# A change to a kernel

A Trainium2 kernel in Tile for eight cores. Each change is traced through the code before it is run; then its result is given, and at the end why.

## The inputs

From the reference program:

~~~python
D_MODEL = 1024
BATCH = 1
SEQ = 512
DEPTH = 2
CHUNK = 64
HEAD_DIM = 64
RET_HEADS = 6
SB_HEADS = 6
GLA_HEADS = 4
RET_W = RET_HEADS * HEAD_DIM
SB_W = SB_HEADS * HEAD_DIM
GLA_W = GLA_HEADS * HEAD_DIM
GLA_GATE_RANK = 16
GLA_TAU = 16.0
D_FF = 2816
FFN_CONV = 3
SB_BLOCK = 128
ROPE_BASE = 10000.0
EPS = 1e-6
IN_COLS = 4 * RET_W + 3 * SB_W + 4 * GLA_W + GLA_GATE_RANK
kernel_name = "hybrid_retention_stickbreak_gla_convffn"
_drawn_inputs = setup_float32
def setup_float32(seed: int = 0) -> dict:
    key = jax.random.key(0)
    ks = jax.random.split(key, 20)
    f32 = jnp.float32
    nrm = lambda k, shape, sc: jax.random.normal(k, shape, f32) * sc
    L, D = DEPTH, D_MODEL
    return {
        "x": nrm(ks[0], (BATCH, SEQ, D), 1.0),
        "c": nrm(ks[1], (BATCH, D), 1.0),
        "ada_w": nrm(ks[2], (L, D, 6 * D), 0.5 * D ** -0.5),
        "ada_b": nrm(ks[3], (L, 6 * D), 0.02),
        "pre_mix_g": 1.0 + nrm(ks[4], (L, D), 0.05),
        "post_mix_g": 1.0 + nrm(ks[5], (L, D), 0.05),
        "w_in": nrm(ks[6], (L, D, IN_COLS), D ** -0.5),
        "gla_w2": nrm(ks[7], (L, GLA_GATE_RANK, GLA_W), GLA_GATE_RANK ** -0.5),
        "gla_b": nrm(ks[8], (L, GLA_W), 0.1),
        "ret_norm_g": 1.0 + nrm(ks[9], (L, RET_W), 0.05),
        "gla_norm_g": 1.0 + nrm(ks[10], (L, GLA_W), 0.05),
        "w_out": nrm(ks[11], (L, D, D), D ** -0.5),
        "pre_ffn_g": 1.0 + nrm(ks[12], (L, D), 0.05),
        "post_ffn_g": 1.0 + nrm(ks[13], (L, D), 0.05),
        "w_up": nrm(ks[14], (L, D, 2 * D_FF), D ** -0.5),
        "conv_w": nrm(ks[15], (L, FFN_CONV, D_FF), FFN_CONV ** -0.5),
        "conv_b": nrm(ks[16], (L, D_FF), 0.02),
        "w_down": nrm(ks[17], (L, D_FF, D), D_FF ** -0.5),
    }
def setup_float32(seed=0):
    import zlib
    import numpy as np
    out = dict(_drawn_inputs(seed))
    spreads = {}
    factors = {'gla_b': 6.36,
     'ret_norm_g': 4.789,
     'gla_norm_g': 5.187,
     'post_ffn_g': 2.82,
     'conv_b': 7.504}
    for name, (base, spread) in spreads.items():
        noise = np.random.default_rng([zlib.crc32(name.encode()), seed]).standard_normal(out[name].shape)
        drawn = base * np.exp(spread * noise) if base else spread * noise
        out[name] = __import__('jax').numpy.asarray(drawn.astype(out[name].dtype))
    for name, factor in factors.items():
        out[name] = (out[name] * factor).astype(out[name].dtype)
    return out
def setup_inputs():
    return {k: jnp.asarray(v).astype(jnp.bfloat16) for k, v in setup_float32(0).items()}
~~~

## The kernel

This version passes the check below. Parts that the changes do not touch are left out, as marked.

~~~python
import numpy as np
import ml_dtypes
from contextlib import ExitStack
import concourse.bass as bass
from concourse import mybir
BF = mybir.dt.bfloat16
F32 = mybir.dt.float32
AF = mybir.ActivationFunctionType
OP = mybir.AluOpType
AX = mybir.AxisListType
G8 = [list(range(8))]
EPS = 1e-6
BIG = float(2.0 ** 60)
CORES = ("core_a", "core_b", "hbm")
NLE = "natural_log_exp_and_others"
def input_shard_spec():
    return {
        "conv_w": (None, None, CORES),
        "conv_b": (None, CORES),
    }
def _bf(a):
    return np.ascontiguousarray(a).astype(ml_dtypes.bfloat16)
def _tables():
    cos = np.ones((8, 128, 512), np.float32)
    sin = np.zeros((8, 128, 512), np.float32)
    fl = np.zeros((8, 128, 12), np.float32)
# ... lines 27 to 30 left out
    for r in range(8):
        if r < 6:
            cos[r, 0:32], cos[r, 32:64] = c, c
            sin[r, 0:32], sin[r, 32:64] = s, -s
            fl[r, 0:64, 1] = np.log1p(-(2.0 ** (-5.0 - r)))
            fl[r, :, 2] = -1.0 / 64
            fl[r, :, 3] = 1.0
            fl[r, 64:, 3] = 0.125
            fl[r, :, 7] = 1.0
# ... lines 40 to 45 left out
        else:
            fl[r, :, 0] = -1.0 / 16
            fl[r, :, 3] = 1.0
            fl[r, :, 4] = 1.0
            fl[r, :, 6] = 1.0
# ... lines 51 to 59 left out
    same = (i[:, None] // 64) == (i[None, :] // 64)
    mats = np.zeros((128, 5, 128), np.float32)
# ... lines 62 to 67 left out
    wide = np.zeros((128, 3, 512), np.float32)
    wide[:, 0, 0:256] = np.tile((i[:, None] % 64) <= j[None, :], (1, 4))
    wide[:, 0, 256:512] = np.tile((i[:, None] % 64) > j[None, :], (1, 4))
    wide[:, 1] = np.tile(np.where(i[:, None] >= i[None, :], -30000.0, 0.0), (1, 4))
# ... lines 72 to 77 left out
def kernel(tc, ins, outs):
    with tc.manual_schedule(engines={mybir.EngineType.Activation, mybir.EngineType.DVE, mybir.EngineType.PE,
                                     mybir.EngineType.SP}):
        _body(tc, ins, outs)
def _body(tc, ins, outs):
# ... lines 83 to 94 left out
    with ExitStack() as es:
        cp = es.enter_context(tc.sbuf_pool(name="const", bufs=1))
        wp = es.enter_context(tc.sbuf_pool(name="wts", bufs=1))
        sp = es.enter_context(tc.sbuf_pool(name="work", bufs=1))
        pp = es.enter_context(tc.psum_pool(name="ps", bufs=6))
        pw = es.enter_context(tc.psum_pool(name="psw", bufs=1))
        dp = es.enter_context(tc.tile_pool(name="dr", bufs=1, space=bass.MemoryType.DRAM))
        xf = wp.tile([128, 4, 1024], BF, name="xf", tag="wd0")
        xsq = wp.tile([128, 2, 1024], BF, name="xsq", tag="wd1")
        mats = cp.tile([128, 5, 128], BF, name="mats")
        for i in range(4):
            sy.dma_start(out=xf[:, i, :], in_=ins["x"][0, 128 * i:128 * i + 128, :])
            if i == 0:
                smalls = cp.tile([96, 128], BF, name="smalls")
# ... lines 109 to 115 left out
        Y = sy.snap(((pid + 2) // 8) * pid * 64)
# ... lines 117 to 122 left out
        def ps(name, dt=F32, shape=None):
            return pp.tile(shape or [128, 512], dt, name=name, tag="b")
        def wb(name, shape=None):
            return sp.tile(shape or [128, 512], BF, name=name, tag="b", bufs=18)
        def wf(name, shape=None):
            return sp.tile(shape or [128, 512], F32, name=name, tag="f", bufs=5)
        def sm(name, shape, bufs=2, dt=F32):
            return sp.tile(shape, dt, name=name, tag=name, bufs=bufs)
        def after(ins_, on):
            tc.add_manual_dep(ins_.ins, on.ins.name, mybir.DependencyInfo(mybir.DependencyClass.Sync, mybir.DependencyReason.DATA),
                              reason="keeps out of the way of the exchanges")
# ... lines 134 to 136 left out
        def ld(**kw):
            d = sy.dma_start(**kw)
            if len(hist) >= 4:
                after(d, hist[-4])
            hist.append(d)
            return d
        s.preload_act_table_set("silu_and_others")
        ADA = {}
        def load_ada(key, l, c0, n, tag):
            a = ADA[key] = wp.tile([128, 8, n], BF, name=f"ada{key}", tag=tag)
            step = 4 if n < 768 else 2
            return [ld(out=a[:, k:k + step, :], in_=ins["ada_w"][l, 128 * k:128 * (k + step), bass.ds(c0, n)].rearrange("(k p) n -> p k n", p=128))
                    for k in range(0, 8, step)][0]
# ... lines 150 to 154 left out
        fl = cp.tile([128, 12], F32, name="fl")
        sy.dma_start(out=fl[:], in_=d_fl[bass.ds(pid, 1)].rearrange("o p f -> p (o f)"))
        f32c = cp.tile([128, 256], F32, name="f32c")
        xin = sp.tile([128, 512], BF, name="xin", tag="b", bufs=18)
        W = [dict(wi=wp.tile([128, 8, 544], BF, name=f"wi{l}", tag=f"wi{l}")) for l in range(2)]
        def col(a, b):
            return P64 + a + isg * b + Y
        def load_in(l, part):
            wi = W[l]["wi"]
            src = ins["w_in"][l]
            first = None
            if part == 0:
                first = sy.dma_start(out=wi[:, :, 512:528], in_=src[:, 3712:3728].rearrange("(k p) n -> p k n", p=128))
            for j, d in (((2, 128), (3, 192), (0, 0), (1, 64)), ((6, 384), (7, 448)), ((4, 256), (5, 320)))[part]:
                dm = sy.dma_start(out=wi[:, :, d:d + 64], in_=src[:, bass.ds(col(*offs[j]), 64)].rearrange("(k p) n -> p k n", p=128))
                first = first or dm
            return first
        def load_out(l):
            wo = W[l]["wo"] = wp.tile([128, 8, 1024], BF, name=f"wo{l}", tag=f"wo{l}")
            src = ins["w_out"][l]
            first = None
            for q in range(2):
                d = ld(out=wo[0:64, 3 * q:3 * q + 3, :], in_=src[192 * q:192 * q + 192, :].rearrange("(r p) n -> p r n", p=64))
                first = first or d
                ld(out=wo[64:128, 3 * q:3 * q + 3, :], in_=src[384 + 192 * q:384 + 192 * q + 192, :].rearrange("(r p) n -> p r n", p=64))
            ld(out=wo[:, 6:8, :], in_=src[768:1024, :].rearrange("(r p) n -> p r n", p=128))
            return first
        def load_up(l):
            wu = W[l]["wu"] = wp.tile([128, 8, 704], BF, name=f"wu{l}", tag=f"wu{l}")
            src = ins["w_up"][l]
            first = None
            for k in range(0, 8, 4):
                for z in range(2):
                    d = ld(out=wu[:, k:k + 4, 352 * z:352 * z + 352],
                                 in_=src[k * 128:(k + 4) * 128, bass.ds(p352 + 2816 * z, 352)].rearrange("(k p) n -> p k n", p=128))
                    first = first or d
            return first
        def load_down(l, i, lo=0, hi=8):
            src = ins["w_down"][l].rearrange("(r q) n -> q r n", q=352)
            rows = 128 if i < 2 else 96
            if lo == 0:
                W[l]["wd", i] = wp.tile([128, 8, 1024], BF, name=f"wd{i}", tag=f"wd{i}")
            w = W[l]["wd", i]
            return [ld(out=w[0:rows, q:q + 1, :], in_=src[128 * i:128 * i + rows, q:q + 1, :]) for q in range(lo, hi)][0]
        for l in range(2):
            g.memset(W[l]["wi"][:, :, 528:544], 0.0)
        cosb = cp.tile([128, 512], BF, name="cosb")
        sinb = cp.tile([128, 512], BF, name="sinb")
        wide = cp.tile([128, 3, 512], BF, name="wide")
        cvt = cp.tile([128, 192], BF, name="cvt")
        gcols = cp.tile([128, 2, 4], BF, name="gcols")
        v.memset(gcols[:], 0.0)
        w2 = cp.tile([128, 2, 128], BF, name="w2")
        v.memset(w2[:], 0.0)
        convr = cp.tile([8, 352], BF, name="convr")
# ... lines 210 to 217 left out
        def small_loads(on):
            ds = []
            for l in range(2):
                ds.append(g.dma_start(out=gcols[0:64, l, 1:2], in_=ins["ret_norm_g"][l, bass.ds(greto, 64)].rearrange("(p o) -> p o", o=1)))
                ds.append(g.dma_start(out=gcols[:, l, 2:3], in_=ins["gla_norm_g"][l, bass.ds(gglao, 128)].rearrange("(p o) -> p o", o=1)))
            for l in range(2):
                ds.append(g.dma_start(out=convr[4 * l:4 * l + 3, :], in_=ins["conv_w"][l]))
                ds.append(g.dma_start(out=convr[4 * l + 3:4 * l + 4, :], in_=ins["conv_b"][l:l + 1, :]))
            for d in ds:
                after(d, on)
        def loads_s(on):
            after(sy.dma_start(out=wide[:], in_=d_wide[:]), on)
            load_in(0, 1)
            load_ada("0b", 0, p512 + 2048, 512, "wd2")
            sy.dma_start(out=cosb[:], in_=d_cos[bass.ds(pid, 1)].rearrange("o p f -> p (o f)"))
            sy.dma_start(out=sinb[:], in_=d_sin[bass.ds(pid, 1)].rearrange("o p f -> p (o f)"))
            sy.dma_start(out=cvt[:], in_=d_cv[bass.ds(pid, 1)].rearrange("o p f -> p (o f)"))
            load_in(0, 2)
            sy.dma_start(out=f32c[:], in_=d_f32c[:])
            for h in range(2):
                sy.dma_start(out=xin[64 * h:64 * h + 64, :], in_=ins["x"][0, bass.ds(P64, 64), 512 * h:512 * h + 512])
        ident, perm, triU, ones, blk = (mats[:, n, :] for n in range(5))
        pairm = f32c[:, 0:128]
        epsb = cp.tile([128, 1], F32, name="epsb")
        v.memset(epsb[:], EPS)
        one64 = cp.tile([128, 64], BF, name="one64")
        v.memset(one64[:], 1.0)
        vm = cp.tile([128, 4, 2, 2, 64], BF, name="vm")
        v.memset(vm[:], 0.0)
        qPz = [cp.tile([128, 512], BF, name=f"qP{z}") for z in range(2)]
        for z in range(2):
            v.memset(qPz[z][:], 0.0)
        acs = cp.tile([128, 8], F32, name="acs")
        v.memset(acs[:], 0.0)
        Brow = cp.tile([128, 3, 1024], BF, name="Brow")
        v.memset(Brow[:], 0.0)
        def mods_local(key, n, ab):
            pm = ps("pm")
            for k in range(8):
                for i in range(n):
                    t.matmul(pm[:, i:i + 1], lhsT=ADA[key][:, k, 128 * i:128 * i + 128], rhs=sc[:, k:k + 1],
                             start=(k == 0 and i == 0), stop=(k == 7), skip_group_check=True)
            ml = cp.tile([128, n], F32, name=f"ml{key}")
            anchor[0] = v.tensor_tensor(ml[:], pm[:, 0:n], ab, OP.add)
            return ml
        def mods_gather(key, l, part0, n, ml):
            mr = cp.tile([128, 8, n], F32, name=f"mr{key}")
            with tc.collective(replica_groups=G8, shared_outs=[mr[:]], sems=1) as cc:
                inc = cc.remote_dma_broadcast_einops(mr[:], ml[:], remote_sem=cc.sems[0], repeat="R p c -> S p R c")
                cc.wait_inc(cc.sems[0], inc, acquire=[mr[:]])
            flat = mr[:].rearrange("p a b -> p (a b)")
            return {(l, part0 + i): flat[:, 8 * i:8 * i + 8] for i in range(n)}
        def warm(n):
            w = pw.tile([128, 2, 512], F32, name="warm", tag="w")
            for _ in range(n):
                t.matmul(w[:, 0, :], lhsT=ident, rhs=mats[:, 0:4, :], start=True, stop=True, skip_group_check=True)
        sc = cp.tile([128, 8], BF, name="sc")
        ssx = sm("ssx", [128, 4], 1)
        rx = sm("rx0", [128, 4], 1)
        gT = cp.tile([128, 4, 2, 8], F32, name="gT")
        adab = cp.tile([128, 2, 6], F32, name="adab")
        def square(i):
            if i % 2 == 0:
                s.activation(xsq[:, 0, :], xf[:, i, :], AF.Square, accum_out=ssx[:, i:i + 1])
            else:
                v.scalar_tensor_tensor(xsq[:, 1, :], xf[:, i, :], 1.0, xf[:, i, :], OP.mult, OP.mult, accum_out=ssx[:, i:i + 1])
# ... lines 284 to 295 left out
        dgx = cp.tile([128, 4, 128], BF, name="dgx")
# ... lines 297 to 299 left out
        KT = [(i, 2 * b + h, 4 * h + 2 * i + b) for i in range(2) for b in range(2) for h in range(2)]
        rows_d = {}
        def rows_a(M, l):
            names = [("G", 0, 0), ("A", 0, 1), ("G", 0, 1), ("B", 0, 1)] if l == 0 else \
                    [("A", 1, 0), ("A", 1, 1), ("G", 1, 0), ("G", 1, 1), ("B", 1, 0), ("B", 1, 1)]
            stack = cp.tile([128, len(names), 8], F32, name=f"stk{l}")
            for q, (kind, _, j) in enumerate(names):
                if kind == "A":
                    v.scalar_tensor_tensor(stack[:, q, :], M[l, 3 * j + 1], 1.0, gT[:, 2 * j, l, :], OP.add, OP.mult)
                elif kind == "B":
                    v.tensor_copy(stack[:, q, :], M[l, 3 * j])
                else:
                    v.tensor_tensor(stack[:, q, :], M[l, 3 * j + 2], gT[:, 2 * j + 1, l, :], OP.mult)
            return stack, names, l
        def rows_b(e, stack, names, l):
            n = len(names) * 8
            nr = sum(key[0] != "B" for key in names)
            nb = len(names) - nr
            pr = ps("pr")
            t.transpose(pr[0:n, 0:128], stack[:].rearrange("p a b -> p (a b)"), f32c[:, 128:256])
            rb = cp.tile([n, 128], BF, name=f"rb{l}")
            v.tensor_copy(rb[:], pr[0:n, 0:128])
            db = dp.tile([n, 128], BF, name=f"db{l}")
            e.dma_start(out=db[:], in_=rb[:])
            tl = cp.tile([128, nr, 512], BF, name=f"rows{l}")
            for h in range(2):
                src = db[0:8 * nr, :].rearrange("(q e) p -> q e p", e=8)[:, 4 * h:4 * h + 4, :].rearrange("q e p -> q (e p)")
                e.dma_start(out=tl[64 * h:64 * h + 64], in_=src.unsqueeze(0).broadcast_to([64, nr, 512]))
            slot = 0 if l == 0 else 1
            e.dma_start(out=Brow[0:1, slot:slot + nb, :].rearrange("o a b -> o (a b)"),
                        in_=db[8 * nr:n, :].rearrange("a b -> (a b)").unsqueeze(0))
            for q, key in enumerate(names):
                rows_d[key] = tl[:, q, :] if q < nr else slot + q - nr
        def hn_tiles():
            return [sp.tile([128, 8, 4, 64], BF, name=f"hn{i}", tag=f"hn{i}", bufs=1) for i in range(2)]
        M = mods_gather("0a", 0, 0, 2, ml0)
        after(load_in(0, 0), anchor[0])
        A0 = cp.tile([128, 8], F32, name="A0")
        v.scalar_tensor_tensor(A0[:], M[0, 1], 1.0, gT[:, 0, 0, :], OP.add, OP.mult)
        B0 = cp.tile([128, 8], F32, name="B0")
# ... lines 340 to 342 left out
        hn = hn_tiles()
# ... lines 344 to 353 left out
        blkc = cp.tile([128, 128], BF, name="blkc")
        gnorm = cp.tile([128, 2], F32, name="gnorm")
        nglab = cp.tile([128, 2], F32, name="nglab")
        v.tensor_scalar(nglab[:], gcols[:, :, 0], -1.0, None, OP.mult)
        v.tensor_scalar(blkc[:], blk, fl[:, 11:12], None, OP.mult)
        x = sp.tile([128, 512], F32, name="xo", tag="xo", bufs=2)
        sx = sm("sx", [128, 1])
        cw = cp.tile([128, 3, 8], F32, name="cw")
        def gate_norms():
            for l in range(2):
                tmp = cp.tile([128, 1], F32, name=f"gtmp{l}")
                v.tensor_scalar(tmp[:], gcols[:, l, 2:3], fl[:, 6:7], None, OP.mult)
                v.scalar_tensor_tensor(gnorm[:, l:l + 1], gcols[:, l, 1:2], fl[:, 5:6], tmp[:], OP.mult, OP.add)
# ... lines 367 to 380 left out
        def post(py, x, sx, l, j, nxt):
# ... lines 382 to 384 left out
            if nxt is not None:
                A = rows_d[("A",) + nxt]
# ... lines 387 to 434 left out
            with tc.collective(replica_groups=G8, shared_outs=[h_[:] for h_ in hn], sems=2) as cc:
                for i in range(2):
# ... lines 437 to 444 left out
                    hl = sp.tile([128, 4, 64], BF, name=f"hl{i}", tag=f"hl{i}", bufs=2)
# ... lines 446 to 452 left out
            xo = sp.tile([128, 512], F32, name="xo", tag="xo", bufs=2)
            v.scalar_tensor_tensor(xo[:], u[:], r[:], x[:], OP.mult, OP.add)
            return xo, sx2, hn
        MM = dict(start=False, stop=False, skip_group_check=True)
        def mixer(hn, l, loads):
            wi = W[l]["wi"]
            pgl, pk, pq = ps("pgl"), ps("pk"), ps("pq")
            def glm(m):
                for j in range(4):
                    n = 4 * m + j
                    i, q, k = KT[n]
                    t.matmul(pgl[32 * j:32 * j + 32, :], lhsT=wi[:, k, 512:544], rhs=hn[i][:, :, q, :],
                             start=(m == 0), stop=(m == 1), tile_position=(0, 32 * j))
            def pm(p, c0, lo, hi):
                for n in range(lo, hi):
                    i, q, k = KT[n]
                    t.matmul(p[:], lhsT=wi[:, k, c0:c0 + 128], rhs=hn[i][:, :, q, :], start=(n == 0), stop=(n == 7))
            glm(0)
            pm(pk, 128, 0, 4)
            pm(pq, 0, 0, 4)
            glm(1)
            gl = wb("gl")
            glc = s.copy(gl[:], pgl[:])
            loads(0, gate[0] or glc)
            pm(pk, 128, 4, 8)
            pga = ps("pga")
            t.matmul(pga[:], lhsT=w2[:, l, :], rhs=gl[:], start=True, stop=True)
            pm(pq, 0, 4, 8)
            spg = wf("spg")
            s.activation(spg[:], pga[:], AF.Softplus, scale=-1.0, bias=nglab[:, l:l + 1])
            kb = wb("kb")
            s.copy(kb[:], pk[:])
            qb = wb("qb")
            s.activation(qb[:], pq[:], AF.Copy, scale=fl[:, 3:4])
            la = wf("la")
            v.tensor_scalar(la[:], spg[:], fl[:, 0:1], fl[:, 1:2], OP.mult, OP.add)
            bc = wf("bc", [128, 8, 64])
            v.tensor_tensor_scan(bc[:].rearrange("p a b -> p (a b)"), wide[:, 2, :], la[:], 0.0, OP.mult, OP.add)
            bm = wf("bm", [128, 8, 64])
            v.tensor_tensor(bm[:], bc[:], bc[:, :, 31:32].broadcast_to([128, 8, 64]), OP.subtract)
            v.tensor_scalar(bm[:], bm[:], 40.0, -40.0, OP.min, OP.max)
            ac = sm("ac", [128, 7], 1)
            g.tensor_tensor(ac[:], bc[:, 1:8, 31], bc[:, 0:7, 31], OP.subtract)
            g.tensor_tensor(ac[:], ac[:], bc[:, 0:7, 63], OP.add)
            pvf = ps("pvf")
            pm(pvf, 384, 0, 3)
            zD, zA, zB = ps("zD"), ps("zA"), ps("zB")
            Q, K = qb[64:128, :], kb[64:128, :]
            t.matmul(zD[:], lhsT=ident, rhs=wide[:, 1, :], start=True, stop=False, skip_group_check=True)
# ... lines 502 to 504 left out
            t.matmul(zA[:, 384:512], lhsT=K[:, 256:384], rhs=Q[:, 384:512], **MM)
            t.matmul(zB[:, 0:256], lhsT=K[:, 128:256], rhs=Q[:, 256:512], start=True, stop=False, skip_group_check=True)
            sD, sA, sB = wb("sD"), wb("sA"), wb("sB", [128, 256])
            s.activation(sD[:], zD[:], AF.Softplus)
            s.activation(sA[:], zA[:], AF.Softplus)
            s.activation(sB[:], zB[:, 0:256], AF.Softplus)
            def rot_c(src, name):
                c1, s1 = wb(name + "c"), wb(name + "s")
                v.tensor_tensor(c1[:], src[:], cosb[:], OP.mult)
                g.tensor_tensor(s1[:], src[:], sinb[:], OP.mult)
                return c1, s1
            def rot_p(cs, name):
                p = ps(name + "p")
                t.matmul(p[:], lhsT=ident, rhs=cs[0][:], start=True, stop=False)
                t.matmul(p[:], lhsT=perm, rhs=cs[1][:], start=False, stop=True)
                return p
            def rot(src, name):
                return rot_p(rot_c(src, name), name)
            s.preload_act_table_set(NLE)
            if l == 0:
                ml0b = mods_local("0b", 4, adab[:, 0, 2:6])
            pm(pvf, 384, 3, 8)
            if l == 0:
                M.update(mods_gather("0b", 0, 2, 4, ml0b))
            krp = rot(kb, "kr")
            qrc = rot_c(qb, "qr")
            vf = wb("vf")
            v.tensor_copy(vf[:], pvf[:])
            pv = pw.tile([128, 4, 256], F32, name="pv", tag="w")
            for tt in range(4):
                t.matmul(pv[:, tt, 0:192], lhsT=vf[:, 128 * tt:128 * tt + 128], rhs=cvt[:], start=True, stop=True, skip_group_check=True)
            qrp = rot_p(qrc, "qr")
            EP, EN = wb("EP"), wb("EN")
            bmf = bm[:].rearrange("p a b -> p (a b)")
            s.activation(EN[:], bmf, AF.Exp, scale=-1.0)
            s.activation(acs[:, 0:7], ac[:], AF.Exp)
            Ar = wb("Ar", [128, 64, 8])
            g.tensor_copy(Ar[:], acs[:].unsqueeze(1).broadcast_to([128, 64, 8]))
            s.activation(EP[:], bmf, AF.Exp)
            def mul(a, b, name):
                o = wb(name)
                v.tensor_tensor(o[:], a[:], b[:], OP.mult)
                return o
            t.matmul(zD[:], lhsT=triU, rhs=sD[:], **MM)
            t.matmul(zA[:], lhsT=triU, rhs=sA[:], **MM)
            t.matmul(zA[:, 0:384], lhsT=ones, rhs=sD[:, 128:512], **MM)
            t.matmul(zA[:, 128:384], lhsT=ones, rhs=sB[:], **MM)
            t.matmul(zA[:, 256:384], lhsT=ones, rhs=sA[:, 384:512], **MM)
            t.matmul(zA[:, 384:512], lhsT=ones, rhs=sD[:, 384:512], **MM)
            aD, aA, aB = wb("aD"), wb("aA"), wb("aB", [128, 256])
            s.activation(aD[:], zD[:], AF.Exp)
            qr = wb("qr")
            s.copy(qr[:], qrp[:])
            s.activation(aA[:], zA[:], AF.Exp)
            kN = mul(krp, EN, "kN")
            vb = wb("vb", [128, 4, 128])
            vsb = wb("vsb", [128, 4, 64])
            v.tensor_copy(vb[:], pv[:, :, 0:128])
            for h in range(2):
                g.tensor_copy(vm[64 * h:64 * h + 64, :, :, h, :], vb[64 * h:64 * h + 64, :, :].rearrange("p a (b c) -> p a b c", b=2))
            kP = mul(krp, EP, "kP")
            for z in range(2):
                pr = slice(64 * z, 64 * z + 64)
                v.tensor_tensor(qPz[z][pr, :], qr[pr, :], EP[pr, :], OP.mult)
            qN = mul(qr, EN, "qN")
            if l == 0:
                rows0 = rows_a(M, 0)
                gate_norms()
            ptk = ps("ptk", BF, [128, 1024])
            for tt in range(4):
                t.transpose(ptk[:, 128 * tt:128 * tt + 128], kN[:, 128 * tt:128 * tt + 128], ident)
            t.matmul(zB[:, 0:256], lhsT=triU, rhs=sB[:], **MM)
            t.matmul(zB[:, 0:256], lhsT=ones, rhs=sD[:, 256:512], **MM)
            t.matmul(zB[:, 128:256], lhsT=ones, rhs=sA[:, 384:512], **MM)
            knT = wb("knT", [128, 4, 128])
            s.copy(knT[:].rearrange("p a b -> p (a b)"), ptk[:, 0:512])
            s.activation(aB[:], zB[:, 0:256], AF.Exp)
            s.copy(vsb[:], pv[:, :, 128:192])
            pg = ps("pg")
            pm(pg, 256, 0, 4)
            pkv = ps("pkv", F32, [128, 64, 8])
            pkr = pkv[:].rearrange("p e c -> p c e")
            for tt in range(4):
                for z in range(2):
                    t.matmul(pkr[64 * z:64 * z + 64, 2 * tt:2 * tt + 2, :], lhsT=knT[:, tt, 64 * z:64 * z + 64],
                             rhs=vm[:, tt, z, :, :], start=True, stop=True, skip_group_check=True)
            pm(pg, 256, 4, 8)
            eg = wb("eg")
            s.activation(eg[:], pg[:], AF.Exp, scale=-1.0)
            Sx = wb("Sx", [128, 64, 8])
            v.tensor_tensor_scan(Sx[:].rearrange("p a b -> p (a b)"), pkv[:].rearrange("p a b -> p (a b)"),
                                 Ar[:].rearrange("p a b -> p (a b)"), 0.0, OP.add, OP.mult)
            if l == 0:
                rows_b(g, *rows0)
            aS = []
            for z in range(2):
                pr = slice(64 * z, 64 * z + 64)
                p = ps(f"pS{z}", F32, [128, 2, 4, 64])
                for m, (a, b) in enumerate(((kN, qPz[z]), (kP, qN))):
                    for c in range(8):
                        h = c % 2
                        cs = slice(64 * c, 64 * c + 64)
                        t.matmul(p[64 * h:64 * h + 64, m, c // 2, :], lhsT=a[pr, cs], rhs=b[pr, cs], start=True, stop=True, skip_group_check=True)
                o = wb(f"aS{z}", [128, 2, 4, 64])
                v.tensor_tensor(o[:].rearrange("p a b c -> p (a b c)"), p[:].rearrange("p a b c -> p (a b c)"), wide[:, 0, :], OP.mult)
                aS.append(o)
            gs = wb("gs")
            s.activation(gs[:], pg[:], AF.Identity, scale=gnorm[:, l:l + 1], bias=fl[:, 9:10])
            v.tensor_scalar(eg[:], eg[:], BIG, None, OP.min)
            lg = wb("lg")
            s.activation(lg[:], eg[:], AF.Ln, bias=1.0)
            sg = wb("sg")
            s.activation(sg[:], lg[:], AF.Exp, scale=fl[:, 8:9])
            gg = mul(gs, sg, "gg")
            po = pw.tile([128, 2, 512], F32, name="po", tag="w")
            ob = po[64:128]
            for h in range(2):
                for j in range(4):
                    t.matmul(ob[:, h, 64 * j:64 * j + 64], lhsT=vsb[:, j, :], rhs=aD[:, 128 * j + 64 * h:128 * j + 64 * h + 64],
                             start=(j == 0), stop=False, skip_group_check=True)
                aAh = aA[:].rearrange("p (b h t) -> p b h t", h=2, t=64)[:, :, h, :]
                aBh = aB[:].rearrange("p (b h t) -> p b h t", h=2, t=64)[:, :, h, :]
                t.matmul(ob[:, h, 64:256], lhsT=vsb[:, 0, :], rhs=aAh[:, 0:3, :], **MM)
                t.matmul(ob[:, h, 128:256], lhsT=vsb[:, 1, :], rhs=aBh, **MM)
                t.matmul(ob[:, h, 192:256], lhsT=vsb[:, 2, :], rhs=aAh[:, 3, :], **MM)
            for z in range(2):
                pr = slice(64 * z, 64 * z + 64)
                for m in range(2):
                    for c in range(8):
                        h, p4 = c % 2, c // 2
                        t.matmul(po[pr, h, 64 * p4:64 * p4 + 64], lhsT=vb[64 * h:64 * h + 64, p4, pr], rhs=aS[z][64 * h:64 * h + 64, m, p4, :],
                                 start=(z == 0 and m == 0 and c < 2), stop=False, skip_group_check=True)
            for c in (2, 4, 6, 1, 3, 5, 7):
                h, p4 = c % 2, c // 2
                for z in range(2):
                    t.matmul(po[64 * z:64 * z + 64, h, 64 * p4:64 * p4 + 64], lhsT=Sx[:].rearrange("p e c -> p c e")[:, c - 1, :],
                             rhs=qPz[z][:, 64 * c:64 * c + 64], start=False, stop=(c >= 6), skip_group_check=True)
            osq = wb("osq", [128, 2, 256])
            lv = wf("lv", [128, 2, 256])
            og = wb("og", [128, 2, 4, 64])
# ... lines 645 to 647 left out
            for h in range(2):
                s.activation(osq[:, h, :], po[:, h, 0:256], AF.Square)
                t.matmul(pvar[h][:, 0:256], lhsT=blkc[:], rhs=osq[:, h, :], start=True, stop=True)
                v.tensor_tensor(og[:, h], po[:, h, 0:256].rearrange("p (a t) -> p a t", t=64), gg[:].rearrange("p (a h t) -> p h a t", h=2, t=64)[:, h], OP.mult)
# ... lines 652 to 660 left out
            rxm = sp.tile([128, 8, 64], BF, name="rxm", tag="rxm")
# ... lines 662 to 677 left out
        def ffn(hn, l, loads):
            wu = W[l]["wu"]
            pvls = [None]
            hx = [sp.tile([128, 8, 64], BF, name=f"hx{i}", tag=f"hx{i}") for i in range(3)]
            def up(p, i, z, lo=0, hi=8):
                n = 128 if i < 2 else 96
                c0 = 352 * z + 128 * i
                for m in range(lo, hi):
                    a, q, k = KT[m]
                    t.matmul(p[0:n, :], lhsT=wu[:, k, c0:c0 + n], rhs=hn[a][:, :, q, :], start=(m == 0), stop=(m == 7))
                    if i == 0 and z == 0 and m == 4:
                        loads(0, gate[0])
# ... lines 690 to 709 left out
            def down(i):
                n = 128 if i < 2 else 96
                wd = W[l]["wd", i]
                for c in range(2):
                    for r in range(8):
                        for h in range(2):
                            m = t.matmul(py[c][64 * h:64 * h + 64, 0:256], lhsT=hx[i][0:n, r, :],
                                         rhs=wd[0:n, r, 512 * h + 256 * c:512 * h + 256 * c + 256],
                                         start=(i == 0 and r == 0), stop=(i == 2 and r == 7), tile_position=(0, 64 * h))
                            if c == 0 and r == 0 and h == 0 and i == 2:
                                anchor[0] = m
# ... lines 721 to 751 left out
        def loads_m(l):
            def f(n, on):
                if n == 0:
                    a = load_out(l)
                    if l == 0:
                        load_ada("1", 1, p768, 768, "wo1")
                    load_down(l, 0, 0, 3 if l == 0 else 8)
                else:
                    a = load_up(l)
                    if l == 0:
                        load_down(l, 0, 3, 7)
                after(a, on)
            return f
# ... lines 765 to 781 left out
        py = mixer(hn, 0, loads_m(0))
        x, sx, hn = post(py, x, sx, 0, 0, (0, 1))
        py = ffn(hn, 0, loads_f(0))
        x, sx, hn = post(py, x, sx, 0, 1, (1, 0))
        py = mixer(hn, 1, loads_m(1))
        x, sx, hn = post(py, x, sx, 1, 0, (1, 1))
        py = ffn(hn, 1, loads_f(1))
        xo = post(py, x, sx, 1, 1, None)
        xa = [sp.tile([128, 8, 256], BF, name=f"xa{i}", tag=f"hn{i}", bufs=1) for i in range(2)]
# ... lines 791 to 799 left out
~~~

## The check

Each version is built for the chip and then run in the instruction-level simulator with its race detector on. The run must end, and the outputs must be finite and agree with the reference within bounds. A version can fail by a data race, a semaphore race, a deadlock, NaN or inf, wrong values, a read of memory that it has not written, or a refusal by the build. The simulator fills memory that was never written with NaN and refuses most reads of bytes that still belong to an earlier tile. Tile gives a tile its slot at its first write; tiles of one tag take their slots in the order in which the code first writes them, while other ready work may be reordered; a deadlock over slots is found when the kernel is built.

## Change 1, to the kernel above

~~~diff
--- before.py
+++ after.py
@@ -32,8 +32,7 @@
         if r < 6:
             cos[r, 0:32], cos[r, 32:64] = c, c
             sin[r, 0:32], sin[r, 32:64] = s, -s
-            fl[r, 0:64, 1] = np.log1p(-(2.0 ** (-5.0 - r)))
-            fl[r, :, 2] = -1.0 / 64
+            fl[r, 0:64, 1] = np.log(np.expm1(-16.0 * np.log1p(-(2.0 ** (-5.0 - r)))))
             fl[r, :, 3] = 1.0
             fl[r, 64:, 3] = 0.125
             fl[r, :, 7] = 1.0
@@ -44,7 +43,7 @@
             fl[r, 64:, 10] = 1.0
             fl[r, 0:64, 11] = 1.0
         else:
-            fl[r, :, 0] = -1.0 / 16
+            fl[r, :, 0] = -1.0
             fl[r, :, 3] = 1.0
             fl[r, :, 4] = 1.0
             fl[r, :, 6] = 1.0
@@ -97,7 +96,7 @@
         wp = es.enter_context(tc.sbuf_pool(name="wts", bufs=1))
         sp = es.enter_context(tc.sbuf_pool(name="work", bufs=1))
         pp = es.enter_context(tc.psum_pool(name="ps", bufs=6))
-        pw = es.enter_context(tc.psum_pool(name="psw", bufs=1))
+        pw = es.enter_context(tc.psum_pool(name="psw", bufs=2))
         dp = es.enter_context(tc.tile_pool(name="dr", bufs=1, space=bass.MemoryType.DRAM))
         xf = wp.tile([128, 4, 1024], BF, name="xf", tag="wd0")
         xsq = wp.tile([128, 2, 1024], BF, name="xsq", tag="wd1")
@@ -242,11 +241,11 @@
         v.memset(epsb[:], EPS)
         one64 = cp.tile([128, 64], BF, name="one64")
         v.memset(one64[:], 1.0)
-        vm = cp.tile([128, 4, 2, 2, 64], BF, name="vm")
-        v.memset(vm[:], 0.0)
         qPz = [cp.tile([128, 512], BF, name=f"qP{z}") for z in range(2)]
         for z in range(2):
             v.memset(qPz[z][:], 0.0)
+        vm = cp.tile([128, 4, 2, 2, 64], BF, name="vm")
+        v.memset(vm[:], 0.0)
         acs = cp.tile([128, 8], F32, name="acs")
         v.memset(acs[:], 0.0)
         Brow = cp.tile([128, 3, 1024], BF, name="Brow")
@@ -268,9 +267,9 @@
             flat = mr[:].rearrange("p a b -> p (a b)")
             return {(l, part0 + i): flat[:, 8 * i:8 * i + 8] for i in range(n)}
         def warm(n):
-            w = pw.tile([128, 2, 512], F32, name="warm", tag="w")
+            w = pw.tile([128, 512], F32, name="warm", tag="w")
             for _ in range(n):
-                t.matmul(w[:, 0, :], lhsT=ident, rhs=mats[:, 0:4, :], start=True, stop=True, skip_group_check=True)
+                t.matmul(w[:], lhsT=ident, rhs=mats[:, 0:4, :], start=True, stop=True, skip_group_check=True)
         sc = cp.tile([128, 8], BF, name="sc")
         ssx = sm("ssx", [128, 4], 1)
         rx = sm("rx0", [128, 4], 1)
@@ -354,7 +353,7 @@
         blkc = cp.tile([128, 128], BF, name="blkc")
         gnorm = cp.tile([128, 2], F32, name="gnorm")
         nglab = cp.tile([128, 2], F32, name="nglab")
-        v.tensor_scalar(nglab[:], gcols[:, :, 0], -1.0, None, OP.mult)
+        v.tensor_scalar(nglab[:], gcols[:, :, 0], fl[:, 0:1], fl[:, 1:2], OP.mult, OP.add)
         v.tensor_scalar(blkc[:], blk, fl[:, 11:12], None, OP.mult)
         x = sp.tile([128, 512], F32, name="xo", tag="xo", bufs=2)
         sx = sm("sx", [128, 1])
@@ -467,35 +466,36 @@
                 for n in range(lo, hi):
                     i, q, k = KT[n]
                     t.matmul(p[:], lhsT=wi[:, k, c0:c0 + 128], rhs=hn[i][:, :, q, :], start=(n == 0), stop=(n == 7))
-            glm(0)
             pm(pk, 128, 0, 4)
             pm(pq, 0, 0, 4)
+            pm(pk, 128, 4, 8)
+            glm(0)
             glm(1)
+            kb = wb("kb")
+            s.copy(kb[:], pk[:])
+            pm(pq, 0, 4, 8)
             gl = wb("gl")
-            glc = s.copy(gl[:], pgl[:])
+            glc = v.tensor_copy(gl[:], pgl[:])
             loads(0, gate[0] or glc)
-            pm(pk, 128, 4, 8)
+            def rot_parts(src, name):
+                c1, s1 = wb(name + "c"), wb(name + "s")
+                v.tensor_tensor(c1[:], src[:], cosb[:], OP.mult)
+                for a, b in ((0, 32), (32, 0)):
+                    g.tensor_tensor(s1[a:a + 32, :], src[b:b + 32, :], sinb[b:b + 32, :], OP.mult)
+                return c1, s1
+            def rot_add(cs):
+                v.tensor_tensor(cs[0][0:64, :], cs[0][0:64, :], cs[1][0:64, :], OP.add)
+                return cs[0]
+            krc = rot_parts(kb, "kr")
             pga = ps("pga")
             t.matmul(pga[:], lhsT=w2[:, l, :], rhs=gl[:], start=True, stop=True)
-            pm(pq, 0, 4, 8)
-            spg = wf("spg")
-            s.activation(spg[:], pga[:], AF.Softplus, scale=-1.0, bias=nglab[:, l:l + 1])
-            kb = wb("kb")
-            s.copy(kb[:], pk[:])
             qb = wb("qb")
             s.activation(qb[:], pq[:], AF.Copy, scale=fl[:, 3:4])
-            la = wf("la")
-            v.tensor_scalar(la[:], spg[:], fl[:, 0:1], fl[:, 1:2], OP.mult, OP.add)
-            bc = wf("bc", [128, 8, 64])
-            v.tensor_tensor_scan(bc[:].rearrange("p a b -> p (a b)"), wide[:, 2, :], la[:], 0.0, OP.mult, OP.add)
-            bm = wf("bm", [128, 8, 64])
-            v.tensor_tensor(bm[:], bc[:], bc[:, :, 31:32].broadcast_to([128, 8, 64]), OP.subtract)
-            v.tensor_scalar(bm[:], bm[:], 40.0, -40.0, OP.min, OP.max)
-            ac = sm("ac", [128, 7], 1)
-            g.tensor_tensor(ac[:], bc[:, 1:8, 31], bc[:, 0:7, 31], OP.subtract)
-            g.tensor_tensor(ac[:], ac[:], bc[:, 0:7, 63], OP.add)
+            spg = wf("spg")
+            s.activation(spg[:], pga[:], AF.Softplus, scale=fl[:, 0:1], bias=nglab[:, l:l + 1])
+            qrc = rot_parts(qb, "qr")
             pvf = ps("pvf")
-            pm(pvf, 384, 0, 3)
+            pm(pvf, 384, 0, 1)
             zD, zA, zB = ps("zD"), ps("zA"), ps("zB")
             Q, K = qb[64:128, :], kb[64:128, :]
             t.matmul(zD[:], lhsT=ident, rhs=wide[:, 1, :], start=True, stop=False, skip_group_check=True)
@@ -504,82 +504,73 @@
             t.matmul(zA[:, 0:384], lhsT=K[:, 0:128], rhs=Q[:, 128:512], start=True, stop=False, skip_group_check=True)
             t.matmul(zA[:, 384:512], lhsT=K[:, 256:384], rhs=Q[:, 384:512], **MM)
             t.matmul(zB[:, 0:256], lhsT=K[:, 128:256], rhs=Q[:, 256:512], start=True, stop=False, skip_group_check=True)
+            bc = wf("bc", [128, 8, 64])
+            v.tensor_tensor_scan(bc[:].rearrange("p a b -> p (a b)"), wide[:, 2, :], spg[:], 0.0, OP.mult, OP.add)
             sD, sA, sB = wb("sD"), wb("sA"), wb("sB", [128, 256])
             s.activation(sD[:], zD[:], AF.Softplus)
             s.activation(sA[:], zA[:], AF.Softplus)
             s.activation(sB[:], zB[:, 0:256], AF.Softplus)
-            def rot_c(src, name):
-                c1, s1 = wb(name + "c"), wb(name + "s")
-                v.tensor_tensor(c1[:], src[:], cosb[:], OP.mult)
-                g.tensor_tensor(s1[:], src[:], sinb[:], OP.mult)
-                return c1, s1
-            def rot_p(cs, name):
-                p = ps(name + "p")
-                t.matmul(p[:], lhsT=ident, rhs=cs[0][:], start=True, stop=False)
-                t.matmul(p[:], lhsT=perm, rhs=cs[1][:], start=False, stop=True)
-                return p
-            def rot(src, name):
-                return rot_p(rot_c(src, name), name)
             s.preload_act_table_set(NLE)
+            bm = wf("bm", [128, 8, 64])
+            v.tensor_tensor(bm[:], bc[:], bc[:, :, 31:32].broadcast_to([128, 8, 64]), OP.subtract)
+            v.tensor_scalar(bm[:], bm[:], 640.0, -640.0, OP.min, OP.max)
+            ac = sm("ac", [128, 7], 1)
+            v.tensor_tensor(ac[:], bc[:, 1:8, 31], bc[:, 0:7, 31], OP.subtract)
+            v.tensor_tensor(ac[:], ac[:], bc[:, 0:7, 63], OP.add)
             if l == 0:
                 ml0b = mods_local("0b", 4, adab[:, 0, 2:6])
-            pm(pvf, 384, 3, 8)
+            pm(pvf, 384, 1, 8)
             if l == 0:
                 M.update(mods_gather("0b", 0, 2, 4, ml0b))
-            krp = rot(kb, "kr")
-            qrc = rot_c(qb, "qr")
+            kr = rot_add(krc)
             vf = wb("vf")
             v.tensor_copy(vf[:], pvf[:])
-            pv = pw.tile([128, 4, 256], F32, name="pv", tag="w")
-            for tt in range(4):
-                t.matmul(pv[:, tt, 0:192], lhsT=vf[:, 128 * tt:128 * tt + 128], rhs=cvt[:], start=True, stop=True, skip_group_check=True)
-            qrp = rot_p(qrc, "qr")
-            EP, EN = wb("EP"), wb("EN")
-            bmf = bm[:].rearrange("p a b -> p (a b)")
-            s.activation(EN[:], bmf, AF.Exp, scale=-1.0)
-            s.activation(acs[:, 0:7], ac[:], AF.Exp)
-            Ar = wb("Ar", [128, 64, 8])
-            g.tensor_copy(Ar[:], acs[:].unsqueeze(1).broadcast_to([128, 64, 8]))
-            s.activation(EP[:], bmf, AF.Exp)
-            def mul(a, b, name):
-                o = wb(name)
-                v.tensor_tensor(o[:], a[:], b[:], OP.mult)
-                return o
+            qr = rot_add(qrc)
             t.matmul(zD[:], lhsT=triU, rhs=sD[:], **MM)
             t.matmul(zA[:], lhsT=triU, rhs=sA[:], **MM)
             t.matmul(zA[:, 0:384], lhsT=ones, rhs=sD[:, 128:512], **MM)
             t.matmul(zA[:, 128:384], lhsT=ones, rhs=sB[:], **MM)
             t.matmul(zA[:, 256:384], lhsT=ones, rhs=sA[:, 384:512], **MM)
             t.matmul(zA[:, 384:512], lhsT=ones, rhs=sD[:, 384:512], **MM)
+            pv = pw.tile([128, 4, 128], F32, name="pv", tag="w")
+            for tt in range(4):
+                t.matmul(pv[:, tt, :], lhsT=vf[:, 128 * tt:128 * tt + 128], rhs=cvt[:, 0:128], start=True, stop=True, skip_group_check=True)
+                t.matmul(zB[:, 256 + 64 * tt:320 + 64 * tt], lhsT=vf[:, 128 * tt:128 * tt + 128], rhs=cvt[:, 128:192], **MM)
+            t.matmul(zB[:, 0:256], lhsT=triU, rhs=sB[:], **MM)
+            t.matmul(zB[:, 0:256], lhsT=ones, rhs=sD[:, 256:512], **MM)
+            t.matmul(zB[:, 128:256], lhsT=ones, rhs=sA[:, 384:512], **MM)
+            EP, EN = wb("EP"), wb("EN")
+            bmf = bm[:].rearrange("p a b -> p (a b)")
+            s.activation(EN[:], bmf, AF.Exp, scale=1.0 / 16)
+            s.activation(acs[:, 0:7], ac[:], AF.Exp, scale=-1.0 / 16)
+            s.activation(EP[:], bmf, AF.Exp, scale=-1.0 / 16)
+            Ar = wb("Ar", [128, 64, 8])
+            g.tensor_copy(Ar[:], acs[:].unsqueeze(1).broadcast_to([128, 64, 8]))
+            def mul(a, b, name):
+                o = wb(name)
+                v.tensor_tensor(o[:], a[:], b[:], OP.mult)
+                return o
+            kN = mul(kr, EN, "kN")
+            ptk = pw.tile([128, 1024], BF, name="ptk", tag="w")
+            for tt in range(4):
+                t.transpose(ptk[:, 128 * tt:128 * tt + 128], kN[:, 128 * tt:128 * tt + 128], ident)
+            vb = wb("vb", [128, 4, 128])
+            v.tensor_copy(vb[:], pv[:])
+            for h in range(2):
+                g.tensor_copy(vm[64 * h:64 * h + 64, :, :, h, :], vb[64 * h:64 * h + 64, :, :].rearrange("p a (b c) -> p a b c", b=2))
             aD, aA, aB = wb("aD"), wb("aA"), wb("aB", [128, 256])
             s.activation(aD[:], zD[:], AF.Exp)
-            qr = wb("qr")
-            s.copy(qr[:], qrp[:])
-            s.activation(aA[:], zA[:], AF.Exp)
-            kN = mul(krp, EN, "kN")
-            vb = wb("vb", [128, 4, 128])
-            vsb = wb("vsb", [128, 4, 64])
-            v.tensor_copy(vb[:], pv[:, :, 0:128])
-            for h in range(2):
-                g.tensor_copy(vm[64 * h:64 * h + 64, :, :, h, :], vb[64 * h:64 * h + 64, :, :].rearrange("p a (b c) -> p a b c", b=2))
-            kP = mul(krp, EP, "kP")
+            knT = wb("knT", [128, 4, 128])
+            s.copy(knT[:].rearrange("p a b -> p (a b)"), ptk[:, 0:512])
+            kP = mul(kr, EP, "kP")
             for z in range(2):
                 pr = slice(64 * z, 64 * z + 64)
                 v.tensor_tensor(qPz[z][pr, :], qr[pr, :], EP[pr, :], OP.mult)
             qN = mul(qr, EN, "qN")
-            if l == 0:
-                rows0 = rows_a(M, 0)
-                gate_norms()
-            ptk = ps("ptk", BF, [128, 1024])
-            for tt in range(4):
-                t.transpose(ptk[:, 128 * tt:128 * tt + 128], kN[:, 128 * tt:128 * tt + 128], ident)
-            t.matmul(zB[:, 0:256], lhsT=triU, rhs=sB[:], **MM)
-            t.matmul(zB[:, 0:256], lhsT=ones, rhs=sD[:, 256:512], **MM)
-            t.matmul(zB[:, 128:256], lhsT=ones, rhs=sA[:, 384:512], **MM)
-            knT = wb("knT", [128, 4, 128])
-            s.copy(knT[:].rearrange("p a b -> p (a b)"), ptk[:, 0:512])
+            s.activation(aA[:], zA[:], AF.Exp)
             s.activation(aB[:], zB[:, 0:256], AF.Exp)
-            s.copy(vsb[:], pv[:, :, 128:192])
+            vsb = wb("vsb", [128, 4, 64])
+            s.copy(vsb[:].rearrange("p a b -> p (a b)"), zB[:, 256:512])
             pg = ps("pg")
             pm(pg, 256, 0, 4)
             pkv = ps("pkv", F32, [128, 64, 8])
@@ -588,26 +579,28 @@
                 for z in range(2):
                     t.matmul(pkr[64 * z:64 * z + 64, 2 * tt:2 * tt + 2, :], lhsT=knT[:, tt, 64 * z:64 * z + 64],
                              rhs=vm[:, tt, z, :, :], start=True, stop=True, skip_group_check=True)
-            pm(pg, 256, 4, 8)
-            eg = wb("eg")
-            s.activation(eg[:], pg[:], AF.Exp, scale=-1.0)
             Sx = wb("Sx", [128, 64, 8])
             v.tensor_tensor_scan(Sx[:].rearrange("p a b -> p (a b)"), pkv[:].rearrange("p a b -> p (a b)"),
                                  Ar[:].rearrange("p a b -> p (a b)"), 0.0, OP.add, OP.mult)
-            if l == 0:
-                rows_b(g, *rows0)
+            pS = [ps(f"pS{z}", F32, [128, 2, 4, 64]) for z in range(2)]
+            for m, (a, b) in enumerate(((kN, qPz), (kP, (qN, qN)))):
+                for c in range(8):
+                    h = c % 2
+                    cs = slice(64 * c, 64 * c + 64)
+                    for z in range(2):
+                        pr = slice(64 * z, 64 * z + 64)
+                        t.matmul(pS[z][64 * h:64 * h + 64, m, c // 2, :], lhsT=a[pr, cs], rhs=b[z][pr, cs], start=True, stop=True, skip_group_check=True)
+            pm(pg, 256, 4, 8)
             aS = []
             for z in range(2):
-                pr = slice(64 * z, 64 * z + 64)
-                p = ps(f"pS{z}", F32, [128, 2, 4, 64])
-                for m, (a, b) in enumerate(((kN, qPz[z]), (kP, qN))):
-                    for c in range(8):
-                        h = c % 2
-                        cs = slice(64 * c, 64 * c + 64)
-                        t.matmul(p[64 * h:64 * h + 64, m, c // 2, :], lhsT=a[pr, cs], rhs=b[pr, cs], start=True, stop=True, skip_group_check=True)
                 o = wb(f"aS{z}", [128, 2, 4, 64])
-                v.tensor_tensor(o[:].rearrange("p a b c -> p (a b c)"), p[:].rearrange("p a b c -> p (a b c)"), wide[:, 0, :], OP.mult)
+                v.tensor_tensor(o[:].rearrange("p a b c -> p (a b c)"), pS[z][:].rearrange("p a b c -> p (a b c)"), wide[:, 0, :], OP.mult)
                 aS.append(o)
+            if l == 0:
+                rows0 = rows_a(M, 0)
+                gate_norms()
+            eg = wb("eg")
+            s.activation(eg[:], pg[:], AF.Exp, scale=-1.0)
             gs = wb("gs")
             s.activation(gs[:], pg[:], AF.Identity, scale=gnorm[:, l:l + 1], bias=fl[:, 9:10])
             v.tensor_scalar(eg[:], eg[:], BIG, None, OP.min)
@@ -616,29 +609,32 @@
             sg = wb("sg")
             s.activation(sg[:], lg[:], AF.Exp, scale=fl[:, 8:9])
             gg = mul(gs, sg, "gg")
-            po = pw.tile([128, 2, 512], F32, name="po", tag="w")
-            ob = po[64:128]
+            po = [pw.tile([128, 512], F32, name=f"po{h}", tag="w") for h in range(2)]
+            Sr = Sx[:].rearrange("p e c -> p c e")
+            for n, c in enumerate((2, 1, 4, 3, 6, 5, 7)):
+                h, p4 = c % 2, c // 2
+                for z in range(2):
+                    t.matmul(po[h][64 * z:64 * z + 64, 64 * p4:64 * p4 + 64], lhsT=Sr[:, c - 1, :], rhs=qPz[z][:, 64 * c:64 * c + 64],
+                             start=(n < 2), stop=False, skip_group_check=True)
             for h in range(2):
+                ob = po[h][64:128]
                 for j in range(4):
-                    t.matmul(ob[:, h, 64 * j:64 * j + 64], lhsT=vsb[:, j, :], rhs=aD[:, 128 * j + 64 * h:128 * j + 64 * h + 64],
-                             start=(j == 0), stop=False, skip_group_check=True)
+                    t.matmul(ob[:, 64 * j:64 * j + 64], lhsT=vsb[:, j, :], rhs=aD[:, 128 * j + 64 * h:128 * j + 64 * h + 64],
+                             **MM)
                 aAh = aA[:].rearrange("p (b h t) -> p b h t", h=2, t=64)[:, :, h, :]
                 aBh = aB[:].rearrange("p (b h t) -> p b h t", h=2, t=64)[:, :, h, :]
-                t.matmul(ob[:, h, 64:256], lhsT=vsb[:, 0, :], rhs=aAh[:, 0:3, :], **MM)
-                t.matmul(ob[:, h, 128:256], lhsT=vsb[:, 1, :], rhs=aBh, **MM)
-                t.matmul(ob[:, h, 192:256], lhsT=vsb[:, 2, :], rhs=aAh[:, 3, :], **MM)
+                t.matmul(ob[:, 64:256], lhsT=vsb[:, 0, :], rhs=aAh[:, 0:3, :], **MM)
+                t.matmul(ob[:, 128:256], lhsT=vsb[:, 1, :], rhs=aBh, **MM)
+                t.matmul(ob[:, 192:256], lhsT=vsb[:, 2, :], rhs=aAh[:, 3, :], **MM)
             for z in range(2):
                 pr = slice(64 * z, 64 * z + 64)
                 for m in range(2):
                     for c in range(8):
                         h, p4 = c % 2, c // 2
-                        t.matmul(po[pr, h, 64 * p4:64 * p4 + 64], lhsT=vb[64 * h:64 * h + 64, p4, pr], rhs=aS[z][64 * h:64 * h + 64, m, p4, :],
-                                 start=(z == 0 and m == 0 and c < 2), stop=False, skip_group_check=True)
-            for c in (2, 4, 6, 1, 3, 5, 7):
-                h, p4 = c % 2, c // 2
-                for z in range(2):
-                    t.matmul(po[64 * z:64 * z + 64, h, 64 * p4:64 * p4 + 64], lhsT=Sx[:].rearrange("p e c -> p c e")[:, c - 1, :],
-                             rhs=qPz[z][:, 64 * c:64 * c + 64], start=False, stop=(c >= 6), skip_group_check=True)
+                        t.matmul(po[h][pr, 64 * p4:64 * p4 + 64], lhsT=vb[64 * h:64 * h + 64, p4, pr], rhs=aS[z][64 * h:64 * h + 64, m, p4, :],
+                                 start=False, stop=(m == 1 and c >= 6), skip_group_check=True)
+            if l == 0:
+                rows_b(g, *rows0)
             osq = wb("osq", [128, 2, 256])
             lv = wf("lv", [128, 2, 256])
             og = wb("og", [128, 2, 4, 64])
@@ -646,9 +642,10 @@
             mx = wb("mx")
             pvar = [ps(f"pvar{h}") for h in range(2)]
             for h in range(2):
-                s.activation(osq[:, h, :], po[:, h, 0:256], AF.Square)
+                s.activation(osq[:, h, :], po[h][:, 0:256], AF.Square)
                 t.matmul(pvar[h][:, 0:256], lhsT=blkc[:], rhs=osq[:, h, :], start=True, stop=True)
-                v.tensor_tensor(og[:, h], po[:, h, 0:256].rearrange("p (a t) -> p a t", t=64), gg[:].rearrange("p (a h t) -> p h a t", h=2, t=64)[:, h], OP.mult)
+            for h in range(2):
+                v.tensor_tensor(og[:, h], po[h][:, 0:256].rearrange("p (a t) -> p a t", t=64), gg[:].rearrange("p (a h t) -> p h a t", h=2, t=64)[:, h], OP.mult)
             for h in range(2):
                 s.activation(lv[:, h, :], pvar[h][:, 0:256], AF.Ln, bias=fl[:, 10:11])
                 s.activation(rs[:, h].rearrange("p a t -> p (a t)"), lv[:, h, :], AF.Exp, scale=-0.5)
~~~

### Trace

**Step 1. Hunks, in diff order.**
- `_tables`: `fl` column 1 rewritten, column 2 no longer set on ranks 0 to 5, column 0 becomes -1.0 on ranks 6 and 7.
- `psw` pool: `bufs` 1 to 2.
- `vm` and `qPz` allocations swapped.
- `warm`: tile is [128,512] F32.
- `nglab`: `gcols*fl0 + fl1`.
- Mixer head: `glm` order, `gl` copied by VectorE, rotary by shifted GpSimd products plus a VectorE add, `la` removed, `ac` on VectorE.
- Middle: clamp ±640, `Exp` scales of ±1/16, `pv` one bank, `vsb` source in `zB[:, 256:512]`, `ptk` in tag `w`.
- `pS` pair interleaved; `rows_a`, `gate_norms` and `rows_b` moved later.
- `po` becomes two one-bank tiles, with the state product first.
- Norm: squares for both h, then `og` for both h.

**Step 2. Gate arithmetic.** Is the sign and the factor 16 carried everywhere? For GLA the old value was `la = -1/16*softplus(-pga - b)`. Now `spg = softplus(-pga + nglab)` with `nglab = -b + 0`, so `bc` is -16 times the old one. For retention fl0 is 0 as printed, so `spg = softplus(log(expm1(L))) = L` with L = -16·log gamma. Rank 0 gives L = 0.508 and an argument of -0.41; rank 5 gives L = 0.0156 and about -4.15. Both are well conditioned. The old EN was exp(-bm), now exp(bm/16); the old EP was exp(bm), now exp(-bm/16); `acs` takes -1/16. The clamp 40·16 = 640 matches. The arithmetic agrees.

**Step 3. Partitions 64 to 127 on ranks 0 to 5.** There fl1 is 0, so `spg` is 0.693 where `la` used to be 0. Can that leak? `bc` reaches about 44, `bm` about ±22, and the exponent about ±1.4, all finite. Those rows meet `vb[..., 64:128]` through `aS[1]`, and reach `Sx` through `vm[:, tt, 1]`. In the earlier version decay 1 on those rows would already have added an unwanted linear attention into `po[64:128]` unless `cvt[:, 64:128]` is zero there. The `d_cv` builder is left out, but the printed old lines only make sense with zero columns, and zero times finite stays zero.

**Step 4. Column 2.** No printed line reads `fl[:, 2:3]`. Readers could sit in left-out lines; nothing is claimed about them.

**Step 5. Rotary.** Does the shifted product equal the permuted one? For (a,b) = (0,32), `s1[0:32] = src[32:64]*sinb[32:64]`, which is -s times the second half. For (32,0), `s1[32:64]` is +s times the first half. Added to `src*cos`, this is the standard rotation, assuming that `perm` swapped halves (its builder is left out). Rows 64 and up have sin zero by the initial `np.zeros`, and `rot_add` touches only 0:64, which are exactly the `s1` rows written. On ranks 6 and 7 sin is zero as far as printed. The in-place add reads and writes the same addresses. The sum is rounded once to bf16, where `krp` was F32; that is one bf16 rounding among several.

**Step 6. Operand legality of the shift.** Both GpSimd inputs start at the same partition, 32 or 0, and the output at the other. Starts are quadrant multiples and each covers 32 partitions. The Trainium skill describes cores working on their own 16 partitions and does not state whether the output start may differ from the inputs' start. No PSUM operand is involved: `src` is `kb` or `qb`. This stays a residual doubt, not a finding.

**Step 7. PSUM space and tag `w`.** Old: 6 + 1·2 banks. New: 6 + 2·1. Sizes: `warm` 512·4 = 2048 bytes, `pv` 4·128·4 = 2048, `ptk` 1024·2 = 2048, `po[h]` 2048. Eight banks in all. First-write order after `warm`: `pv`, `ptk`, `po[0]` (c=2), `po[1]` (c=1). `pv` is released by the `vb` copy and `ptk` by the `knT` copy; both come before the `po` matmuls and need nothing from them. No cycle.

**Step 8. Tag `b` in PSUM, six slots.** First writes: `pk`, `pq`, `pgl`, `pga`, `pvf`, `zD`; then `zA` needs `pk`, released by the `kb` copy, and `zB` needs another from `pgl` (VectorE copy) or `pq`. At `pg` the live ones are `zD`, `zA`, `zB`; then `pkv`, `pS0` fill six, and `pS1` needs `zD`, released by `aD`. ScalarE reaches `aD` after EN, `acs`, EP, which depend on `bm` only. `knT` follows `aD` and waits for `ptk`, whose transposes precede `pg` on TensorE. At l == 0 `pm` is released by the `ml0b` add. The order closes.

**Step 9. SBUF tag `b`, 18 slots.** Order: `xin` first on layer 0, then kb, gl, krc, krs, qb, qrc, qrs, sD, sA, sB, vf, EN, EP, Ar, kN, vb, aD, knT. The 19th, `knT` on layer 0 and `kP` on layer 1, needs one of kb, gl, s1 or vf, all last read earlier. Around `gg`, live tiles are vb, aD, aA, aB, vsb, Sx, two aS and up to five gate tiles, 13, plus four norm tiles, 17, and on layer 0 `xin`, 18. Fits, and the earlier ones free meanwhile. Tag `f` has fewer users than before.

**Step 10. `zB` second half.** Are the bits clear at columns 256:512? `t.matmul(zB[:, 0:256], ..., start=True)` has M = 128, so per the Trainium skill's PSUM page it clears the whole bank on all four quadrants. The four value products for tt = 0, 1, 3 land at 256, 320, 448, each once, without start: overwrite. The earlier ScalarE read of `zB[:, 0:256]` for `sB` shares the tile, so Tile orders it. `vsb` flattened is 256 columns, matching.

**Step 11. `po` flags.** n=0 starts `po[0]` for z=0 and z=1, quadrants 0-1 and 2-3; n=1 does the same for `po[1]`. The rest use start=False: c=4 finds clear bits and overwrites; c=7 is last, at p4=3. Column p4=0 of `po[0]` gets no state term; its first write is `ob` j=0 above partition 64 and `aS` c=0 below, overwriting, then adding. Correct. The K=64 products of row half h go to bank h only, and `pS[z]` keeps row half z in its own bank, so row tiles do not share a bank.

**Step 12. Moved producers.** `gate_norms` still precedes `gs`, and `rows_a` precedes `rows_b`, which precedes `post`. VectorE waits on the gather in `rows_a` with its own sender `ml0b` earlier in the queue. `glc` is now a VectorE instruction, used only as a dependency source. `acs[:, 7]` stays 0 from its memset. `qPz` rows are memset before use, and `mul` is defined before `kN`.

**Step 13. Weighing.** No printed line leads to a fault. The riskiest new access is the value product into `zB[:, 256:512]` without start, closed by the bank-wide clear of the first `zB` matmul. Residual doubt lies in the partition-shifted GpSimd product and in unseen readers of column 2. The forecast is a pass.

Verdict before the run: it passes the check (chance of passing: 80 in 100).

### Result

The version passed the check.

## Why change 1 passed

A near version failed with a data race:

~~~text
concourse.bass_interp.WorkerRaceCondition: Worker process crashed during simulation: 1 (exit code 1), 2 (exit code 1), 3 (exit code 1), 4 (exit code 1), 5 (exit code 1), 6 (exit code 1), 7 (exit code 1), 8 (exit code 1)
[cut]
~~~

From that version to this one (the hunks that bear on the fault; one other is left out):

~~~diff
--- before.py
+++ after.py
@@ -242,4 +242,9 @@
         one64 = cp.tile([128, 64], BF, name="one64")
         v.memset(one64[:], 1.0)
+        qPz = [cp.tile([128, 512], BF, name=f"qP{z}") for z in range(2)]
+        for z in range(2):
+            v.memset(qPz[z][:], 0.0)
+        vm = cp.tile([128, 4, 2, 2, 64], BF, name="vm")
+        v.memset(vm[:], 0.0)
         acs = cp.tile([128, 8], F32, name="acs")
         v.memset(acs[:], 0.0)
@@ -552,4 +557,6 @@
             vb = wb("vb", [128, 4, 128])
             v.tensor_copy(vb[:], pv[:])
+            for h in range(2):
+                g.tensor_copy(vm[64 * h:64 * h + 64, :, :, h, :], vb[64 * h:64 * h + 64, :, :].rearrange("p a (b c) -> p a b c", b=2))
             aD, aA, aB = wb("aD"), wb("aA"), wb("aB", [128, 256])
             s.activation(aD[:], zD[:], AF.Exp)
@@ -557,5 +564,7 @@
             s.copy(knT[:].rearrange("p a b -> p (a b)"), ptk[:, 0:512])
             kP = mul(kr, EP, "kP")
-            qP = mul(qr, EP, "qP")
+            for z in range(2):
+                pr = slice(64 * z, 64 * z + 64)
+                v.tensor_tensor(qPz[z][pr, :], qr[pr, :], EP[pr, :], OP.mult)
             qN = mul(qr, EN, "qN")
             s.activation(aA[:], zA[:], AF.Exp)
@@ -568,13 +577,12 @@
             pkr = pkv[:].rearrange("p e c -> p c e")
             for tt in range(4):
-                for h in range(2):
-                    for z in range(2):
-                        t.matmul(pkr[64 * z:64 * z + 64, 2 * tt + h, :], lhsT=knT[64 * h:64 * h + 64, tt, 64 * z:64 * z + 64],
-                                 rhs=vb[64 * h:64 * h + 64, tt, 64 * z:64 * z + 64], start=True, stop=True, skip_group_check=True)
+                for z in range(2):
+                    t.matmul(pkr[64 * z:64 * z + 64, 2 * tt:2 * tt + 2, :], lhsT=knT[:, tt, 64 * z:64 * z + 64],
+                             rhs=vm[:, tt, z, :, :], start=True, stop=True, skip_group_check=True)
             Sx = wb("Sx", [128, 64, 8])
             v.tensor_tensor_scan(Sx[:].rearrange("p a b -> p (a b)"), pkv[:].rearrange("p a b -> p (a b)"),
                                  Ar[:].rearrange("p a b -> p (a b)"), 0.0, OP.add, OP.mult)
             pS = [ps(f"pS{z}", F32, [128, 2, 4, 64]) for z in range(2)]
-            for m, (a, b) in enumerate(((kN, qP), (kP, qN))):
+            for m, (a, b) in enumerate(((kN, qPz), (kP, (qN, qN)))):
                 for c in range(8):
                     h = c % 2
@@ -603,9 +611,15 @@
             gg = mul(gs, sg, "gg")
             po = [pw.tile([128, 512], F32, name=f"po{h}", tag="w") for h in range(2)]
+            Sr = Sx[:].rearrange("p e c -> p c e")
+            for n, c in enumerate((2, 1, 4, 3, 6, 5, 7)):
+                h, p4 = c % 2, c // 2
+                for z in range(2):
+                    t.matmul(po[h][64 * z:64 * z + 64, 64 * p4:64 * p4 + 64], lhsT=Sr[:, c - 1, :], rhs=qPz[z][:, 64 * c:64 * c + 64],
+                             start=(n < 2), stop=False, skip_group_check=True)
             for h in range(2):
                 ob = po[h][64:128]
                 for j in range(4):
                     t.matmul(ob[:, 64 * j:64 * j + 64], lhsT=vsb[:, j, :], rhs=aD[:, 128 * j + 64 * h:128 * j + 64 * h + 64],
-                             start=(j == 0), stop=False, skip_group_check=True)
+                             **MM)
                 aAh = aA[:].rearrange("p (b h t) -> p b h t", h=2, t=64)[:, :, h, :]
                 aBh = aB[:].rearrange("p (b h t) -> p b h t", h=2, t=64)[:, :, h, :]
@@ -613,11 +627,4 @@
                 t.matmul(ob[:, 128:256], lhsT=vsb[:, 1, :], rhs=aBh, **MM)
                 t.matmul(ob[:, 192:256], lhsT=vsb[:, 2, :], rhs=aAh[:, 3, :], **MM)
-            Sr = Sx[:].rearrange("p e c -> p c e")
-            for n, c in enumerate((2, 1, 4, 3, 6, 5, 7)):
-                h, p4 = c % 2, c // 2
-                for z in range(2):
-                    pr = slice(64 * z, 64 * z + 64)
-                    t.matmul(po[h][pr, 64 * p4:64 * p4 + 64], lhsT=Sr[pr, c - 1, :], rhs=qP[pr, 64 * c:64 * c + 64],
-                             start=(z == 0 and n < 2), stop=False, skip_group_check=True)
             for z in range(2):
                 pr = slice(64 * z, 64 * z + 64)
~~~

The easiest place to break is PSUM under row-tiled matmuls. The PSUM skill page decides the case: different row tiles must not write one bank at once, and those of one tiling mode in one bank × quadrant raise `PSUM_COLLISION`. Tile gives two TensorE writes to one bank queue order only, which is not enough across row tiles.

The near version broke this in two places. Its `pkr` products took `knT[64 * h:64 * h + 64, ...]` for h = 0 and 1 into the same 64 partitions of the one bank `pkv`. Its state product put row half z into `po[h][pr, ...]`, where the `aS` products then write from row half h; for z different from h these are different row tiles in one bank × quadrant. The run ended in `WorkerRaceCondition`. The message names no pair, so the run does not tell which of the two sites it reports; this version removes both.

This version contracts over all 128 rows: `lhsT=knT[:, tt, 64 * z:64 * z + 64]` with `rhs=vm[:, tt, z, :, :]`, and `lhsT=Sr[:, c - 1, :]` with `rhs=qPz[z][...]`. The zeros memset in `vm` and `qPz` remove the unwanted half. The half-row products that remain keep one row half per bank: `aS` half h goes to `po[h]`, half z goes to `pS[z]`, and the products of `K` and `Q` into `zD`, `zA` and `zB` all take rows 64 to 127.

The trace in hindsight. The forecast was right. Step 11 decided it: "row tiles do not share a bank". It covers `po` and `pS` but never examines `pkv`, the near version's other site, and step 13 ranks `zB` as the riskiest access instead.

Step 8 is false in "EN, `acs`, EP, which depend on `bm` only": `acs` reads `ac`, which comes from `bc`. Both come from the same scan, so the order still closes. Step 10 counts four value products but lists only tt = 0, 1, 3 at 256, 320, 448; tt = 2 lands at column 384, also once and on a clear bit, so its conclusion stands.

Steps 3 and 5 rested on the left-out builders of `cvt` and `perm`, and step 9's norm tiles partly on left-out lines. The pass settles, for the simulator, the shifted GpSimd operands of step 6 and the unseen readers of column 2; on a chip step 6 is not run.

To carry over. When matmuls are cut to half the contraction rows or their order into PSUM changes, list the row half of every matmul writing each bank. Two row halves of one tiling mode must not write one bank × quadrant unordered: use, for example, separate banks or quadrants, the same rows for both, a zero-padded full contraction, or a wait or an explicit drain between them.
